# A change to a kernel

A Trainium2 kernel in raw Bass. Each change is traced through the code before it is run; then its result is given, and at the end why.

## The inputs

From the reference program:

~~~python
D_MODEL = 1024
BATCH = 1
SEQ = 256
DEPTH = 2
N_EVEN = (DEPTH + 1) // 2
N_ODD = DEPTH // 2
D_FF = 2816
NORM_EPS = 1e-6
ATTN_HEADS = 8
HEAD_DIM = 64
ATTN_WIDTH = ATTN_HEADS * HEAD_DIM
ROT_DIM = HEAD_DIM // 4
ROPE_THETA = 500000.0
MOBA_BLOCK = 256
MOBA_TOPK = 3
MOBA_Q_CHUNK = 32
LRU_WIDTH = 512
LRU_HEADS = 8
LRU_HEAD_DIM = LRU_WIDTH // LRU_HEADS
LRU_CONV = 4
LRU_C = 8.0
AB_IN = 3 * ATTN_WIDTH + 2 * LRU_WIDTH
AB_OUT = ATTN_WIDTH + LRU_WIDTH
SC_WIDTH = D_MODEL
SC_CONV = 3
DEPTH_2 = 1
GRID_W = 64
CTX_LEN = 256
MIX_WIDTH = D_MODEL
FOURIER_HEAD_DIM = 64
FOURIER_WIDTH = MIX_WIDTH // 4
FOURIER_HEADS = FOURIER_WIDTH // FOURIER_HEAD_DIM
SSD_WIDTH = MIX_WIDTH - FOURIER_WIDTH
SSD_HEAD_DIM = 64
SSD_HEADS = SSD_WIDTH // SSD_HEAD_DIM
SSD_GROUPS = 4
SSD_STATE = 128
GROUP_STATE = SSD_GROUPS * SSD_STATE
CONV_WIDTH = 3
CHUNK = 128
N_MOD = 9
MACARON_WEIGHT = 0.5
EPS = 1e-6
CONV_DIM = GROUP_STATE + SSD_WIDTH + GROUP_STATE
_drawn_inputs = setup_inputs
def setup_inputs(seed=0):
    out = dict(first_inputs(seed))
    for name, value in second_inputs(seed + 1).items():
        if name != "x":
            out[name + "_2"] = value
    return out
def setup_inputs(seed=0):
    import zlib
    import numpy as np
    out = dict(_drawn_inputs(seed))
    spreads = {}
    factors = {'lru_gate_a_b': 27.893,
     'lru_gate_x_b': 8.0,
     'ctx_2': 35.912,
     'ada_b_2': 3.429,
     'ffn1_norm_pre_2': 2.83,
     'ffn1_norm_post_2': 3.506,
     'conv_b_2': 8.0,
     'd_skip_2': 30.123,
     'ffn2_norm_pre_2': 3.141,
     'ffn2_norm_post_2': 3.976,
     'c_ctx_2': 4.283}
    for name, (base, spread) in spreads.items():
        noise = np.random.default_rng([zlib.crc32(name.encode()), seed]).standard_normal(out[name].shape)
        drawn = base * np.exp(spread * noise) if base else spread * noise
        out[name] = jnp.asarray(drawn.astype(out[name].dtype))
    for name, factor in factors.items():
        out[name] = (out[name] * factor).astype(out[name].dtype)
    return out
~~~

## The kernel

This version passes the check below. Parts that the changes do not touch are left out, as marked.

~~~python
from contextlib import ExitStack
import numpy as np
import concourse.bass as bass
from concourse import mybir
F32 = mybir.dt.float32
F32R = mybir.dt.float32r
ACT = mybir.ActivationFunctionType
ALU = mybir.AluOpType
AX = mybir.AxisListType
P = 128
D = 1024
KT = D // P
TOK = 256
TT = TOK // P
LOW = 32
FF = 2816
FS = 256
STEPS = FF // FS
HEADS, HD = 8, 64
HALF_ROT = HD // 8
LRU_W = 512
LT = LRU_W // P
LRU_CONV = 4
LRU_C = 8.0
SC_CONV = 3
SSD_H, SSD_P = 12, 64
SSD_W = SSD_H * SSD_P
SSD_G = 4
GW = SSD_W // SSD_G
HPG = SSD_H // SSD_G
FOURIER = 256
XBC_T = (512 + SSD_W + 512) // P
CM_T, XS_T, BM_T = 0, 4, 10
NDT = 2 * SSD_H
N_MOD = 9
EPS = 1e-6
SLOT = 1024
RING = 6
SLOTS_FFN = 6 * STEPS
ADA_CH = N_MOD * D // 512
ADA_FIRST = 3
PHASES = [("ffn_0", SLOTS_FFN + 4 * ADA_CH), ("ab", 28), ("ffn_1", SLOTS_FFN),
          ("ctx_ffn", SLOTS_FFN), ("ffn_2", SLOTS_FFN), ("sc", 32), ("ctx_mix", 11), ("ffn_3", SLOTS_FFN),
          ("ffn_4", SLOTS_FFN), ("ssd", 31), ("ffn_5", SLOTS_FFN)]
BASE, NSLOT = {}, 0
for _name, _n in PHASES:
    BASE[_name] = NSLOT
    NSLOT += _n
SUB = [name for name, _ in PHASES]
FFNS = [s for s, name in enumerate(SUB) if "ffn" in name]
CTX = [SUB.index("ctx_ffn"), SUB.index("ctx_mix")]
TAIL = CTX[1] + 1
WITH_POST = [s for s, name in enumerate(SUB) if name != "ctx_mix"]
MOD = {CTX[0]: (1, 0, 1, 2), CTX[1]: (1, 3, 4, None), SUB.index("ffn_4"): (0, 0, 1, 2), SUB.index("ssd"): (0, 3, 4, 5),
       SUB.index("ffn_5"): (0, 6, 7, 8)}
SOURCE = {s: max([q for q in range(s) if (q in CTX) == (s in CTX)], default=None) for s in range(len(SUB))}
EARLY = [s for s in range(1, len(SUB)) if SOURCE[s] != s - 1]
READY = [s for s in EARLY if s in FFNS and s - 1 in FFNS]
LEFT = {s: 2 if s in WITH_POST else 0 for s in range(len(SUB))}
NORMS = [("pre", 0, t) for t in range(TT)]
for _s in range(len(SUB)):
    _posts = [("post", _s, t) for t in range(TT)] if _s in WITH_POST else []
    _pres = [("pre", _s + 1, t) for t in range(TT)] if _s + 1 < len(SUB) else []
    NORMS += _pres + _posts if _s + 1 in EARLY else _posts + _pres
NORM_N = {k: i + 1 for i, k in enumerate(NORMS)}
PRE_DMA_N, POST_DMA_N, PRE_MOD_N, POST_MOD_N = {}, {}, {}, {}
# ... lines 67 to 71 left out
X_NEW_N = {s: 2 * TT * (i + 1) for i, s in enumerate(WITH_POST)}
FIRST_N = {}
for _s in range(len(SUB)):
    for _k in (["gu"] if _s in FFNS and _s not in READY else []) + (["dn"] if _s in WITH_POST else []):
        FIRST_N[_k, _s] = max(FIRST_N.values(), default=0) + (1 if _k == "gu" else 3)
LAST = [BASE[name] + dict(PHASES)[name] for name in SUB]
APART = ("sc", "ctx_mix")
MIX_AB, MIX_SC, MIX_SSD = 3, 2, 5
MIX0 = {"ab": 0, "sc": MIX_AB, "ssd": MIX_AB + MIX_SC}
def build(nc, weights, x_in, ctx_in, pre_rows, post_rows, small, mod, out):
    with ExitStack() as stack:
        def sb(name, shape, dt=F32):
            return stack.enter_context(nc.sbuf_tensor(name, shape, dt))
        def sem(name):
            return stack.enter_context(nc.semaphore(name))
        raw = sb("raw", [P, RING, SLOT])
        w_hi = sb("w_hi", [P, RING, SLOT], F32R)
        w_lo = sb("w_lo", [P, RING, SLOT], F32R)
        hT_hi = sb("hT_hi", [P, KT, TOK], F32R)
        hT_lo = sb("hT_lo", [P, KT, TOK], F32R)
        actT_hi = sb("actT_hi", [P, 2, TOK], F32R)
# ... lines 93 to 129 left out
        dn = stack.enter_context(nc.psum_tensor("dn", [P, TT, D], F32))
        gu = stack.enter_context(nc.psum_tensor("gu", [P, TT, 512], F32))
        tp = stack.enter_context(nc.psum_tensor("tp", [P, TT, 512], F32))
        def part(at, *shape):
            n = int(np.prod(shape))
            v = arena[:, at:at + n]
            if len(shape) == 2:
                v = v.rearrange("p (a b) -> p a b", a=shape[0])
            elif len(shape) == 3:
                v = v.rearrange("p (a b c) -> p a b c", a=shape[0], b=shape[1])
            return v
        mod_bias = arena[0:2, 0:N_MOD * D]
# ... lines 142 to 166 left out
        conv_y = part(1024 + 2064, KT, TOK)
        row_one = hT_hi[0:SSD_H, 5, 0:SSD_H]
        row_hi, row_lo = (v[0:SSD_H, 6:8, :] for v in (hT_hi, hT_lo))
        xbc_in = part(0, XBC_T, TOK + 2)
        xbc = part(3612, XBC_T, TOK)
# ... lines 172 to 194 left out
        c_ready, c_split_ready = sem("c_ready"), sem("c_split_ready")
        ada_low, ada_out, ada_biased, ada_stored = sem("ada_low"), sem("ada_out"), sem("ada_biased"), sem("ada_stored")
        mixT_psum, mix_hi, mix_lo = sem("mixT_psum"), sem("mix_hi"), sem("mix_lo")
        ab_evac, xc_ready, gates_done, gates_ready = sem("ab_evac"), sem("xc_ready"), sem("gates_done"), sem("gates_ready")
# ... lines 199 to 216 left out
        ALL_LATE = 16 * (len(late_tiles) + 2)
        def stream_of(s):
            return ctx_x if s in CTX else x
        def dn_bank(b):
            return dn[:, b // 2, (b % 2) * 512:(b % 2) * 512 + 512]
        def any_bank(b):
            return dn_bank(b) if b < 4 else gu[:, b - 4, :] if b < 6 else tp[:, b - 6, :]
        def ada_bank(m):
            return dn_bank(m) if m < ADA_FIRST else tp[:, 1, :]
        def last_act(s):
            return (actT_hi, actT_lo) if s == 0 or s + 1 in READY else (hT_hi, hT_lo)
        def xbc_bank(turn, p):
            return dn_bank(p % 4) if turn else any_bank([4, 5, 0, 1, 2][p])
        def in_bank(s, t, half):
            return gu[:, half, :] if t and SUB[s] in APART else tp[:, half, :]
        def half_of(half):
            return slice(half * D // 2, (half + 1) * D // 2)
# ... lines 234 to 236 left out
        def _(sp):
            def load(n_first, r, it):
                n = n_first + r
                if n >= RING:
                    sp.wait_ge(lo_ready, n - RING + 1 + RING * it)
                sp.dma_start(raw[:, r, :], weights[bass.ts(n + RING * it, P), :]).then_inc(landed[r], 16)
            sp.dma_start(x[:], x_in.rearrange("(t p) d -> p t d", p=P)).then_inc(x_loaded, 16)
            for r in range(RING):
                load(0, r, 0)
            with sp.Fori(0, NSLOT // RING - 1) as it:
                for r in range(RING):
                    load(RING, r, it)
            for t in range(TT):
                sp.wait_ge(x_new, X_NEW_N[len(SUB) - 1] - 2 * TT + 2 * t + 2)
                sp.dma_start(out[t * P:(t + 1) * P, :], x[:, t, :]).then_inc(stored, 16)
            sp.wait_ge(stored, 16 * TT)
        def slot_landed(eng, n, it=0):
            eng.wait_ge(landed[n % RING], 16 * (n // RING + 1) + 16 * it)
        @block.tensor
        def _(pe):
            def transposed(s, t):
                if t and SUB[s] not in APART:
                    pe.wait_ge(hT_lo_ready, 2 * (TT * s + t))
                for half in range(2):
                    pe.wait_ge(xn_ready, 2 * (TT * s + t) + half + 1)
                    for q in range(4):
                        k = 4 * half + q
                        m = pe.transpose(in_bank(s, t, half)[:, q * P:(q + 1) * P], xn[:, t, k * P:(k + 1) * P], ident[:])
                    m.then_inc(hT_psum, 1)
            def hT_there(s, t):
                pe.wait_ge(hT_lo_ready, 2 * (TT * s + t) + 2)
            def half_there(s, t):
                pe.wait_ge(hT_lo_ready, 2 * (TT * s + t) + 1)
            def wide_slot(n, si, tiles, bank, it=0, used=True):
                pe.wait_ge(lo_ready, n + 1 + RING * it)
                r = n % RING
                for kk in range(2):
                    k = 2 * si + kk
                    for t in tiles:
                        for q, (h, w) in enumerate(((hT_hi, w_hi), (hT_lo, w_hi), (hT_hi, w_lo))):
                            m = pe.matmul(bank[:, t, :], h[:, k, t * P:(t + 1) * P],
                                          w[:, r, kk * 512:(kk + 1) * 512],
# ... lines 279 to 282 left out
            def col_slot(n, o):
                pe.wait_ge(lo_ready, n + 1)
                r = n % RING
                for k in range(KT):
                    for q, (h, w) in enumerate(((hT_hi, w_hi), (hT_lo, w_hi), (hT_hi, w_lo))):
                        m = pe.matmul(o, w[:, r, k * P:(k + 1) * P], h[:, k, :],
                                      start=k == 0 and q == 0, stop=k == KT - 1 and q == 2)
                m.then_inc(slot_used, 1)
            def down_slot(n, a_hi, a_lo, k, tiles, start, stop, it=0, used=True):
                pe.wait_ge(lo_ready, n + 1 + RING * it)
                r = n % RING
                for t in tiles:
                    for half in range(2):
                        c = slice(512 * half, 512 * (half + 1))
                        for q, (a, w) in enumerate(((a_hi, w_hi), (a_lo, w_hi), (a_hi, w_lo))):
                            m = pe.matmul(dn[:, t, c], a[:, k, t * P:(t + 1) * P], w[:, r, c],
                                          start=start and q == 0, stop=stop and q == 2)
                        if stop and (half == 0 or not used):
                            m.then_inc(first_tok, 1)
                if used:
                    m.then_inc(slot_used, 1)
            def out_proj(n, order, parts, first=True):
                for i, k in enumerate(order[:-2]):
                    pe.wait_ge(mix_lo, parts[k])
                    down_slot(n + i, hT_hi, hT_lo, k, range(TT), first and i == 0, False)
                for t in range(TT):
                    for i, k in enumerate(order[-2:]):
                        pe.wait_ge(mix_lo, parts[k])
                        down_slot(n + len(order) - 2 + i, hT_hi, hT_lo, k, [t], False, i == 1, used=t == 1)
            def ada_chunk(n, m, it=0, r=0):
                if m >= ADA_FIRST:
                    pe.wait_ge(ada_out, m + ADA_FIRST * it)
                for si in range(4):
                    pe.wait_ge(lo_ready, n + si + 1 + RING * r)
                    for kk in range(2):
                        k = 2 * si + kk
                        for q, w in enumerate((w_hi, w_lo)):
                            mm = pe.matmul(ada_bank(m)[0:64, :], c_split[:, k, :],
                                           w[:, (n + si) % RING, kk * 512:(kk + 1) * 512],
                                           start=k == 0 and q == 0, stop=k == KT - 1 and q == 1)
                    mm.then_inc(slot_used, 1)
            def first_slots(s, n0, between=None):
                transposed(s, 0)
                if between:
                    between()
                half_there(s, 0)
                wide_slot(n0, 0, [0], gu, used=False)
                wide_slot(n0 + 1, 1, [0], gu, used=False)
                hT_there(s, 0)
                transposed(s, 1)
                wide_slot(n0 + 2, 2, [0], gu, used=False)
                m = wide_slot(n0 + 3, 3, [0], gu, used=False)
                if s in FFNS:
                    m.then_inc(first_tok, 1)
                hT_there(s, 1)
                for si in range(4):
                    wide_slot(n0 + si, si, [1], gu)
            def ffn(s, n0):
                c0 = FFNS.index(s) * STEPS
                end = LAST[s] - 2
                def act_transposed(c, it=0, bank=tp[:, 0, :]):
                    pe.wait_ge(act_ready, TT * (c + 1) + TT * it)
                    for t in range(TT):
                        for kk in range(2):
                            m = pe.transpose(bank[:, kk * TOK + t * P:kk * TOK + (t + 1) * P],
                                             act_tok[:, t, kk * P:(kk + 1) * P], ident[:])
                    m.then_inc(actT_psum, 1)
                def gate_up(n, r=0):
                    for si in range(4):
                        wide_slot(n + si, si, range(TT), gu, it=r)
                def down(n, c, first=False, r=0, it=0):
                    pe.wait_ge(actT_lo_ready, c + 1 + it)
                    for kk in range(2):
                        down_slot(n + kk, actT_hi, actT_lo, kk, range(TT), first and kk == 0, False, it=r)
                def step(j, it=0):
                    n = n0 + 4 + 6 * (j - 1)
                    act_transposed(c0 + j - 1, it)
                    gate_up(n, it)
                    if j == 1:
                        if s == TAIL:
                            context_states()
                        if s in EARLY:
                            pe.wait_ge(x_new, X_NEW_N[max(WITH_POST[:WITH_POST.index(s)])])
                    down(n + 4, c0 + j - 1, j == 1, it, it)
                def steps_with_ada(n, j, m, first=False, it=0):
                    r, i2 = 4 * it, 2 * it
                    gate_up(n, r)
                    ada_chunk(n + 4, m, it, r)
                    down(n + 8, c0 + j - 1, first, r, i2)
                    act_transposed(c0 + j, i2)
                    gate_up(n + 10, r)
                    ada_chunk(n + 14, m + 1, it, r)
                    down(n + 18, c0 + j, False, r, i2)
                    act_transposed(c0 + j + 1, i2)
                    ada_chunk(n + 20, m + 2, it, r)
# ... lines 378 to 383 left out
                if s == 0:
                    pe.wait_ge(c_split_ready, 1)
                    for m in range(ADA_FIRST):
                        if m == ADA_FIRST - 1:
                            act_transposed(c0)
                        ada_chunk(n0 + 4 + 4 * m, m)
                    steps_with_ada(n0 + 16, 1, ADA_FIRST, first=True)
                    with pe.Fori(0, STEPS // 2 - 1) as it:
                        steps_with_ada(n0 + 40, 3, 2 * ADA_FIRST, it=it)
# ... lines 393 to 410 left out
                down_slot(end, a_hi, a_lo, 0, [0], False, False, used=False)
                down_slot(end + 1, a_hi, a_lo, 1, [0], False, True, used=False)
                down_slot(end, a_hi, a_lo, 0, [1], False, False)
                down_slot(end + 1, a_hi, a_lo, 1, [1], False, True)
                if s + 1 in READY:
                    hT_there(s + 1, 1)
            def ab(s, n0):
# ... lines 418 to 425 left out
                for gate in range(2):
                    for i in range(LT):
                        m = pe.matmul(dn[:, gate, i * TOK:(i + 1) * TOK], gate_bd[:, gate, i, :], xc[:, i, :],
                                      start=True, stop=True)
                    m.then_inc(gates_done, 1)
                for si in range(4):
# ... lines 432 to 446 left out
                def scores(h):
                    bank = (gu, tp)[(h // 2) % 2][:, h % 2, :]
                    rows = slice(HD * (h % 2), HD * (h % 2) + HD)
                    pe.wait_ge(masked_ready, 3 * (h - 4) + 2) if h >= 4 else pe.wait_ge(qkT_lo, 4)
                    for o, queries, keys in ((bank[:, 0:P], slice(0, P), slice(0, P)),
                                             (bank[:, P:3 * P], slice(P, TOK), slice(0, TOK))):
                        for q, (a, b) in enumerate(((hT_hi, hT_hi), (hT_lo, hT_hi), (hT_hi, hT_lo))):
                            m = pe.matmul(o, a[rows, h // 2, queries], b[rows, HEADS // 2 + h // 2, keys],
                                          start=q == 0, stop=q == 2)
                    m.then_inc(scores_done, 1)
                def weighted(h):
                    pe.wait_ge(expT_ready, h + 1)
                    eT, v = expT[:, h % 2, :], slice(h * HD, (h + 1) * HD)
                    pe.matmul(dn[:, 1, v], eT[:, 0:P], vtok[:, 0, v], start=True, stop=True)
                    pe.matmul(dn[:, 1, 512 + h * HD:512 + (h + 1) * HD], eT[:, P:2 * P], vtok[:, 0, v],
                              start=True, stop=False)
                    m = pe.matmul(dn[:, 1, 512 + h * HD:512 + (h + 1) * HD], eT[:, 2 * P:3 * P], vtok[:, 1, v],
                                  start=False, stop=True)
                    if h == HEADS - 1:
                        m.then_inc(attn_psum, 1)
# ... lines 467 to 501 left out
            def dt_slot(n):
                pe.wait_ge(lo_ready, n + 1)
                r = n % RING
                for t in range(TT):
                    for k in range(KT):
                        for q, (h, w) in enumerate(((hT_hi, w_hi), (hT_lo, w_hi), (hT_hi, w_lo))):
                            m = pe.matmul(tp[:, 0, t * NDT:(t + 1) * NDT], h[:, k, t * P:(t + 1) * P],
                                          w[:, r, k * NDT:(k + 1) * NDT],
                                          start=k == 0 and q == 0, stop=k == KT - 1 and q == 2)
                m.then_inc(slot_used, 1)
# ... lines 512 to 529 left out
            def xbc_slots(n, turn, pairs, pair0):
                for p in range(pairs):
                    if turn and p >= 4:
                        pe.wait_ge(xbc_evac, pair0 + p - 3)
                    if turn == 0 and p == 2:
                        pe.wait_ge(x_new, X_NEW_N[CTX[1] - 1])
                    for q in range(2):
                        col_slot(n + 2 * p + q, xbc_bank(turn, p)[:, q * TOK:(q + 1) * TOK])
                    if p == 1:
                        if turn:
                            pe.wait_ge(wide_ready, 2)
                        log_decays(turn)
            def turned_tile(o, i, t):
                return pe.transpose(o, xbc[:, i, t * P:(t + 1) * P], ident[:])
            def x_tokens():
                for t in range(TT):
                    for i in range(SSD_W // P):
                        m = turned_tile(x_cols[:, t * SSD_W + i * P:t * SSD_W + (i + 1) * P], XS_T + i, t)
                m.then_inc(tokT_psum, 1)
            def ctx_mix(s, n0):
                for t in range(TT):
                    transposed(s, t)
                hT_there(s, 1)
                dt_slot(n0)
                xbc_slots(n0 + 1, 0, 5, 0)
            def context_x_tokens():
                pe.wait_ge(xbc_evac, 5)
                pe.wait_ge(xbc_ready, 3)
                x_tokens()
            def context_b_tokens():
                pe.wait_ge(xbc_ready, 5)
                for t, bank in enumerate((x_cols[:, TT * SSD_W:], tp[:, 1, :])):
                    for i in range(SSD_G):
                        m = turned_tile(bank[:, i * P:(i + 1) * P], BM_T + i, t)
                m.then_inc(tokT_psum, 1)
            def context_states():
                pe.wait_ge(tok_ready, 2 * TT)
                pe.wait_ge(xdt_ready, 2)
                for d in range(2):
                    for g in range(SSD_G):
                        for t in range(TT):
                            m = pe.matmul(dn[:, d, g * 256:g * 256 + GW], bm_tok[:, t, g * P:(g + 1) * P],
                                          x_dt[d][:, t, g * GW:(g + 1) * GW], start=t == 0, stop=t == 1)
                    m.then_inc(state_psum, 1)
                pe.wait_ge(state_ready, 2)
            def ssd(s, n0):
# ... lines 576 to 590 left out
                def context_part(g):
                    if g >= 2:
                        pe.wait_ge(yoff_used, TT * (g - 1))
                    for t in range(TT):
                        for d in range(2):
                            m = pe.matmul((tp, gu)[g % 2][:, t, d * GW:(d + 1) * GW], xbc[:, CM_T + g, t * P:(t + 1) * P],
                                          state0[:, d, g, :], start=True, stop=True)
                    m.then_inc(yoff_psum, 1)
                pe.wait_ge(four_ready, 1)
# ... lines 600 to 607 left out
                for ft in range(2):
                    m = pe.matmul(gu[:, 1, ft * TOK:(ft + 1) * TOK], fourier_bd[:, ft, :], f_T[:, ft, :],
                                  start=True, stop=True)
                m.then_inc(four_psum, 1)
                pe.wait_ge(mix_lo, MIX0["ssd"] + 1)
# ... lines 613 to 616 left out
                def outputs(h):
                    pe.wait_ge(g_ready, h + 1)
                    w, c = decays[h % 3], slice(h * SSD_P, (h + 1) * SSD_P)
                    sums = [[(0, 0), (512, 1)], [(128, 0), (256, 1)]]
                    for t in range(TT):
                        for q, (at, st) in enumerate(sums[t]):
                            m = pe.matmul(dn[:, t, c], w[:, at:at + P], xs_tok[:, st, c], start=q == 0, stop=q == 1)
                    m.then_inc(y_psum, 1)
                def correlations(g):
                    if g >= 2:
                        pe.wait_ge(cb_ready, g - 1)
                    for st in range(TT):
                        m = pe.matmul(tp[:, g % 2, st * TOK:(st + 1) * TOK], xbc[:, BM_T + g, st * P:(st + 1) * P],
                                      xbc[:, CM_T + g, :], start=True, stop=True)
                    m.then_inc(cb_psum, 1)
                def log_rows(h):
                    if h >= 2:
                        pe.wait_ge(arg_ready, h - 1)
                    for q, row in enumerate((row_hi, row_lo)):
                        m = pe.matmul(gu[:, h % 2, :], row_one[:, h:h + 1].broadcast_to([SSD_H, P]),
                                      row.rearrange("p d l -> p (d l)"), start=q == 0, stop=q == 1)
                    m.then_inc(rows_psum, 1)
                pe.wait_ge(row_split, 1)
                log_rows(0)
                correlations(0)
                log_rows(1)
                for h in range(SSD_H):
                    if h % HPG == 0 and h // HPG + 1 < SSD_G:
                        correlations(h // HPG + 1)
                    if h + 2 < SSD_H:
                        log_rows(h + 2)
                    outputs(h)
                pe.wait_ge(y_taken, 1)
                for k in range(2):
                    down_slot(n0 + 23 + k, hT_hi, hT_lo, k, range(TT), k == 0, False)
                for t in range(TT):
                    pe.wait_ge(y_ready, t + 1)
                    for i in range(SSD_W // P):
                        o = tp[:, t, i * P:(i + 1) * P] if i < 4 else gu[:, t, (i - 4) * P:(i - 3) * P]
                        m = pe.transpose(o, y_sum[:, t, i * P:(i + 1) * P], ident[:])
                        if i in (3, 5):
                            m.then_inc(mixT_psum, 1)
                out_proj(n0 + 25, range(2, KT), [MIX0["ssd"] + MIX_SSD] * KT, first=False)
            pe.wait_ge(consts, 16)
            for s, name in enumerate(SUB):
                {"ctx_mix": ctx_mix, "ab": ab, "sc": sc, "ssd": ssd}.get(name, ffn)(s, BASE[name])
        @block.scalar
        def _(act):
            def copy(o, i, done, **kw):
                act.activation(o, i, ACT.Copy, **kw).then_inc(done, 1)
            def upper(n, it=0):
                if n >= NSLOT:
                    return
                slot_landed(act, n, it)
                if n >= RING:
                    act.wait_ge(slot_used, n - RING + 1 + RING * it)
                copy(w_hi[:, n % RING, :], raw[:, n % RING, :], hi_ready)
            def after_slots(n, count, it=0):
                for q in range(count):
                    upper(n + q + RING, it)
            def out_squares(s):
                factor = 0.5 if s in FFNS else 1.0
                for t in range(TT):
                    for half in range(2):
                        if t == 0 or half == 0:
                            act.wait_ge(first_tok, FIRST_N["dn", s] - 2 + 2 * t + half)
                        else:
                            act.wait_ge(slot_used, LAST[s])
                        c = half_of(half)
                        act.activation(xn[:, t, c], dn[:, t, c], ACT.Square, scale=1.0 / (factor * D ** 0.5),
                                       accum_out=ssq[:, 2 + t, half:half + 1]).then_inc(ssq_ready, 1)
            def in_squares(s, tiles=range(TT)):
                for t in tiles:
                    for half in range(2):
                        if SOURCE[s] is not None:
                            act.wait_ge(x_new, X_NEW_N[SOURCE[s]] - 2 * TT + 2 * t + half + 1)
                        else:
                            act.wait_ge(ctx_loaded if s in CTX else x_loaded, 16)
                        c = half_of(half)
                        act.activation(xn[:, t, c], stream_of(s)[:, t, c], ACT.Square, scale=1.0 / D ** 0.5,
                                       accum_out=ssq[:, t, half:half + 1]).then_inc(ssq_ready, 1)
            def in_upper(s, tiles=range(TT)):
                for t in tiles:
                    for half in range(2):
                        act.wait_ge(hT_psum, 2 * (TT * s + t) + half + 1)
                        copy(hT_hi[:, 4 * half:4 * half + 4, t * P:(t + 1) * P],
                             in_bank(s, t, half).rearrange("p (k c) -> p k c", k=4), hT_hi_ready)
            def ada_lower(n, m, r=0):
                act.wait_ge(slot_used, n + RING * r)
                if 0 < m < ADA_FIRST:
                    act.wait_ge(ada_out, m)
                copy(mod_low, ada_bank(m)[LOW:LOW + 2, :], ada_low)
            def ffn(s, n0):
                c0 = FFNS.index(s) * STEPS
                def act_upper(c, it=0, o=actT_hi, bank=tp[:, 0, :]):
                    act.wait_ge(actT_psum, c + 1 + it)
                    copy(o[:, 0:2, :], bank.rearrange("p (k c) -> p k c", k=2), actT_hi_ready)
                def gate(t):
                    act.activation(silu[:, t, :], gu[:, t, 0:FS], ACT.Silu).then_inc(silu_ready, 1)
                def gates(n, r=0):
                    act.wait_ge(slot_used, n + 4 + RING * r)
                    gate(0)
                    gate(1)
# ... lines 720 to 782 left out
            def lru_gates():
                for g, o in enumerate((rgate, igate)):
                    act.wait_ge(gates_done, g + 1)
                    for i in range(LT):
                        act.activation(o[:, i, :], dn[:, g, i * TOK:(i + 1) * TOK], ACT.Sigmoid,
                                       bias=lru_cols[:, i, 5 + g:6 + g]).then_inc(gates_ready, 1)
                act.wait_ge(lru_c_ready, 1)
                act.wait_ge(gates_ready, LT)
                for i in range(LT):
                    act.activation(th[:, i, :], rgate[:, i, :], ACT.Tanh, scale=lru_tmp[:, 6, i:i + 1]).then_inc(lru_tanh, 1)
                for i in range(LT):
                    act.activation(decay[:, i, :], rgate[:, i, :], ACT.Exp, scale=lru_tmp[:, 7, i:i + 1]).then_inc(lru_decay, 1)
            def ab(s, n0):
# ... lines 796 to 800 left out
                for t in range(TT):
                    copy(qk[:, t, 0:HEADS, :], gu[:, t, :].rearrange("p (h d) -> p h d", h=HEADS), ab_evac, scale=HD ** -0.5)
                act.wait_ge(ada_stored, 16 * (ADA_CH // ADA_FIRST))
                for pair in range(2):
                    after_slots(n0 + 4 + 2 * pair, 2)
# ... lines 806 to 824 left out
                for which, bank in enumerate((tp, gu)):
                    for half in range(2):
                        act.wait_ge(qkT_psum, 2 * which + half + 1)
                        k = HEADS // 2 * which + 2 * half
                        copy(hT_hi[:, k:k + 2, :], bank[:, half, :].rearrange("p (a c) -> p a c", a=2), qkT_hi)
                act.wait_ge(lru_ratio, 1)
                act.activation(th[:, :, :], th[:, :, :], ACT.Sqrt).then_inc(lru_root, 1)
                def turned(h):
                    act.wait_ge(expT_psum, h + 1)
                    copy(expT[:, h % 2, :], dn[:, 0, (h % 2) * 512:(h % 2) * 512 + 3 * P], expT_ready)
# ... lines 835 to 843 left out
                act.wait_ge(rec_ready, 1)
                copy(hT_hi[:, 4:8, :], gelu[:, :, :], mix_hi)
                for t in range(TT):
                    act.wait_ge(mixT_psum, t + 1)
                    copy(hT_hi[:, 0:4, t * P:(t + 1) * P], tp[:, t, :].rearrange("p (k c) -> p k c", k=4), mix_hi)
                after_slots(n0 + 20, 6)
            def sc(s, n0):
                for i in range(KT):
# ... lines 852 to 855 left out
                    if i < KT - 1:
                        after_slots(n0 + 3 * i, 3)
                    if i == 4 and s + 1 in EARLY:
                        in_squares(s + 1)
                act.wait_ge(slot_used, n0 + 3 * KT)
# ... lines 861 to 870 left out
                def convolved(p):
                    act.wait_ge(conv_done, pair0 + p + 1)
                    for q in range(2):
                        i = tile0 + 2 * p + q
                        m = act.activation(xbc[:, i, :], xbc[:, i, :], ACT.Silu, bias=ssd_cols[:, i, 3:4])
                    m.then_inc(xbc_ready, 1)
# ... lines 877 to 902 left out
            def x_tokens(turn):
                act.wait_ge(tokT_psum, 2 * turn + 1)
                for t in range(TT):
                    copy(xs_tok[:, t, :], x_cols[:, t * SSD_W:(t + 1) * SSD_W], tok_ready)
            def ctx_mix(s, n0):
                dt_and_conv(0, n0, 5, 0, XS_T)
            def context_b_tokens():
                act.wait_ge(tokT_psum, 2)
                for t, bank in enumerate((x_cols[:, TT * SSD_W:], tp[:, 1, :])):
                    copy(bm_tok[:, t, :], bank, tok_ready)
            def context_states():
                for d in range(2):
                    act.wait_ge(state_psum, d + 1)
                    copy(state0[:, d, :, :], dn[:, d, :].rearrange("p (g c) -> p g c", g=SSD_G)[:, :, 0:GW], state_ready)
# ... lines 917 to 982 left out
        def _(dve):
            steps = [0]
            def then(ins):
                steps[0] += 1
                ins.then_inc(dve_step, 1)
                dve.wait_ge(dve_step, steps[0])
            def rest(n, it=0):
                if n >= NSLOT:
                    return
                dve.wait_ge(hi_ready, n + 1 + RING * it)
                r = n % RING
                dve.tensor_tensor(w_lo[:, r, :], raw[:, r, :], w_hi[:, r, :].bitcast(F32),
                                  ALU.subtract).then_inc(lo_ready, 1)
            def after_slots(n, count, it=0):
                for q in range(count):
                    rest(n + q + RING, it)
            def lower(o, i, hi, done):
                dve.tensor_tensor(o, i, hi.bitcast(F32), ALU.subtract).then_inc(done, 1)
            def post_normalised(s, t, half):
                dve.wait_ge(rstd_ready, NORM_N["post", s, t])
                if s in MOD:
                    dve.wait_ge(post_mod, POST_MOD_N[s])
                else:
                    dve.wait_ge(row_post, POST_DMA_N[s])
                c = half_of(half)
                then(dve.scalar_tensor_tensor(xn[:, t, c], dn[:, t, c], rstd[:, 2 + t:3 + t], post_row[:, c],
                                              ALU.mult, ALU.mult))
            def added(s, t, half):
                xt = stream_of(s)[:, t, half_of(half)]
                dve.tensor_tensor(xt, xt, xn[:, t, half_of(half)], ALU.add).then_inc(x_new, 1)
            def residual(s, tiles=range(TT)):
                for t in tiles:
                    for half in range(2):
                        post_normalised(s, t, half)
                        added(s, t, half)
            def to_next(s):
                residual(s, [0])
                for half in range(2):
                    post_normalised(s, 1, half)
                normalised(s + 1, [0])
                for half in range(2):
                    added(s, 1, half)
                in_lower(s + 1, [0])
                normalised(s + 1, [1])
                in_lower(s + 1, [1])
# ... lines 1028 to 1042 left out
            def in_lower(s, tiles=range(TT)):
                for t in tiles:
                    for half in range(2):
                        c = (slice(None), slice(4 * half, 4 * half + 4), slice(t * P, (t + 1) * P))
                        dve.wait_ge(hT_hi_ready, 2 * (TT * s + t) + half + 1)
                        lower(hT_lo[c], in_bank(s, t, half).rearrange("p (k c) -> p k c", k=4), hT_hi[c], hT_lo_ready)
            def log1p(tiles):
                u, s1, s2, acc = tiles
                then(dve.tensor_scalar(s1, u, 2.0, None, ALU.add))
                then(dve.reciprocal(s2, s1))
                then(dve.tensor_tensor(s1, u, s2, ALU.mult))
                then(dve.tensor_tensor(s2, s1, s1, ALU.mult))
                then(dve.tensor_scalar(acc, s2, 1.0 / 17, None, ALU.mult))
                for k in range(15, 2, -2):
                    then(dve.scalar_tensor_tensor(acc, acc, 1.0 / k, s2, ALU.add, ALU.mult))
                then(dve.scalar_tensor_tensor(acc, acc, 1.0, s1, ALU.add, ALU.mult))
            def split_c():
                dve.wait_ge(c_ready, 1)
                dve.wait_ge(halves, 2)
                for v in range(2):
                    then(dve.tensor_copy(c_split[:, :, v], silu_c[:, v, :]))
                    m = dve.tensor_tensor(c_split[:, :, LOW + v], silu_c[:, v, :], c_split[:, :, v].bitcast(F32), ALU.subtract)
                m.then_inc(c_split_ready, 1)
            def ada_sum(m, group, it=0):
                dve.wait_ge(ada_low, m + 1 + ADA_FIRST * it)
                if group:
                    dve.wait_ge(ada_biased, group + it)
                at = m % ADA_FIRST * 512
                dve.tensor_tensor(mod_sum[:, at:at + 512], ada_bank(m)[0:2, :], mod_low, ALU.add).then_inc(ada_out, 1)
            def ffn(s, n0):
                c0 = FFNS.index(s) * STEPS
                def act_lower(c, it=0, o=(actT_hi, actT_lo), bank=tp[:, 0, :]):
                    dve.wait_ge(actT_hi_ready, c + 1 + it)
                    lower(o[1][:, 0:2, :], bank.rearrange("p (k c) -> p k c", k=2), o[0][:, 0:2, :], actT_lo_ready)
                def gated(c, t, it=0):
                    dve.wait_ge(silu_ready, TT * c + t + 1 + TT * it)
                    dve.tensor_tensor(act_tok[:, t, :], silu[:, t, :], gu[:, t, FS:512], ALU.mult).then_inc(act_ready, 1)
                def gates(c, it=0):
                    gated(c, 0, it)
                    gated(c, 1, it)
# ... lines 1083 to 1145 left out
            def ab(s, n0):
# ... lines 1147 to 1155 left out
                dve.tensor_scalar(lru_tmp[:, 7, :], lru_tmp[:, 5, :], -LRU_C, None, ALU.mult).then_inc(lru_c_ready, 1)
                after_slots(n0, 4)
                dve.wait_ge(ada_stored, 16 * (ADA_CH // ADA_FIRST))
                then(dve.memset(lx[:, :, 0:LRU_CONV - 1], 0.0))
                after_slots(n0 + 4, 4)
                dve.wait_ge(ab_evac, 4)
                for j in range(LRU_CONV):
                    for i in range(LT):
                        src, w = lx[:, i, j:j + TOK], lru_cols[:, i, j:j + 1]
                        if j == 0:
                            m = dve.tensor_scalar(xc[:, i, :], src, w, lru_cols[:, i, 4:5], ALU.mult, ALU.add)
                        else:
                            m = dve.scalar_tensor_tensor(xc[:, i, :], src, w, xc[:, i, :], ALU.mult, ALU.add)
                    if j < LRU_CONV - 1:
                        then(m)
                    else:
                        m.then_inc(xc_ready, 1)
                after_slots(n0 + 8, 5)
                dve.wait_ge(lru_decay, LT)
                then(dve.tensor_tensor(rgate[:, :, :], decay[:, :, :], decay[:, :, :], ALU.mult))
                dve.scalar_tensor_tensor(th[:, :, :], rgate[:, :, :], 1.0, th[:, :, :], ALU.add, ALU.mult).then_inc(lru_ratio, 1)
                after_slots(n0 + 13, 3)
                then(dve.tensor_tensor(igate[:, :, :], igate[:, :, :], xc[:, :, :], ALU.mult))
                dve.wait_ge(ab_evac, 8)
                half = [qk[:, :, :, q * HALF_ROT:(q + 1) * HALF_ROT] for q in range(2)]
                turn = [rope[:, :, q, :].unsqueeze(2).broadcast_to([P, TT, 2 * HEADS, HALF_ROT]) for q in range(2)]
                tmp = [v.rearrange("p (n t h d) -> p n t h d", n=2, t=TT, h=2 * HEADS) for v in (rope_t, rope_u)]
                for q in range(2):
                    for c in range(2):
                        m = dve.tensor_tensor(tmp[q][:, c], half[q], turn[c], ALU.mult)
                then(m)
                dve.tensor_tensor(half[0], tmp[0][:, 0], tmp[1][:, 1], ALU.subtract)
                dve.tensor_tensor(half[1], tmp[1][:, 0], tmp[0][:, 1], ALU.add).then_inc(roped, 1)
                after_slots(n0 + 16, 4)
                for which, bank in enumerate((tp, gu)):
                    for half in range(2):
                        k = HEADS // 2 * which + 2 * half
                        dve.wait_ge(qkT_hi, 2 * which + half + 1)
                        lower(hT_lo[:, k:k + 2, :], bank[:, half, :].rearrange("p (a c) -> p a c", a=2), hT_hi[:, k:k + 2, :], qkT_lo)
                def recurrence():
                    dve.wait_ge(lru_root, 1)
                    then(dve.tensor_tensor(igate[:, :, :], igate[:, :, :], th[:, :, :], ALU.mult))
                    for i in range(LT):
                        m = dve.tensor_tensor_scan(rgate[:, i, :], decay[:, i, :], igate[:, i, :], 0.0, ALU.mult, ALU.add)
                    then(m)
                    dve.tensor_tensor(gelu[:, :, :], gelu[:, :, :], rgate[:, :, :], ALU.mult).then_inc(rec_ready, 1)
                for h in range(HEADS):
                    if h == 4:
                        recurrence()
                    bank = (gu, tp)[(h // 2) % 2][:, h % 2, :]
                    dve.wait_ge(scores_done, h + 1)
                    if h >= 2:
                        dve.wait_ge(exp_ready, h - 1)
                    for t, c in enumerate((slice(0, P), slice(P, 3 * P))):
                        dve.tensor_tensor_reduce(masked[:, h % 2, c], bank[:, c], causal[:, c], 1.0, -3.0e38,
                                                 ALU.add, ALU.max, soft[:, 0, h, t:t + 1]).then_inc(masked_ready, 1)
                    dve.wait_ge(masked_ready, 3 * h + 2)
                    dve.tensor_scalar(soft[:, 1, h, :], soft[:, 0, h, :], -1.0, None, ALU.mult).then_inc(masked_ready, 1)
                dve.wait_ge(mix_hi, 1)
                lower(hT_lo[:, 4:8, :], gelu[:, :, :], hT_hi[:, 4:8, :], mix_lo)
                dve.wait_ge(exp_ready, HEADS)
                then(dve.reciprocal(soft[:, 3, :, :], soft[:, 2, :, :]))
                dve.wait_ge(attn_psum, 1)
                for t in range(TT):
                    m = dve.tensor_tensor(attn[:, t, :].rearrange("p (h d) -> p h d", h=HEADS),
                                          dn[:, 1, t * 512:(t + 1) * 512].rearrange("p (h d) -> p h d", h=HEADS),
                                          soft[:, 3, :, t].unsqueeze(2).broadcast_to([P, HEADS, HD]), ALU.mult)
                m.then_inc(attn_ready, 1)
                for t in range(TT):
                    c = (slice(None), slice(0, 4), slice(t * P, (t + 1) * P))
                    dve.wait_ge(mix_hi, 2 + t)
                    lower(hT_lo[c], tp[:, t, :].rearrange("p (k c) -> p k c", k=4), hT_hi[c], mix_lo)
                after_slots(n0 + 20, 6)
            def sc(s, n0):
                then(dve.memset(cx[:, :, 0:SC_CONV - 1], 0.0))
                for i in range(KT):
# ... lines 1232 to 1245 left out
                    if i < KT - 1:
                        after_slots(n0 + 3 * i, 3)
                    if i == 4 and s + 1 in EARLY:
                        normalised(s + 1)
                for half in range(2):
                    c = (slice(None), slice(4 * half, 4 * half + 4))
                    dve.wait_ge(mix_hi, MIX0["sc"] + half + 1)
                    lower(hT_lo[c], conv_y[c], hT_hi[c], mix_lo)
                after_slots(n0 + 3 * KT - 3, 3 + KT - 2)
            def dt_and_conv(turn, n0, pairs, pair0, tile0, after):
# ... lines 1256 to 1263 left out
                def both(v):
                    return v.rearrange("p (t h) -> p t h", t=TT)
# ... lines 1266 to 1295 left out
            def heads_of(v):
                return v.rearrange("p (h d) -> p h d", d=SSD_P)
            def x_times(w):
                for d in range(2):
                    for t in range(TT):
                        m = dve.tensor_tensor(heads_of(x_dt[d][:, t, :]), heads_of(xs_tok[:, t, :]),
                                              w[:, t, d * SSD_H:(d + 1) * SSD_H].unsqueeze(2).broadcast_to([P, SSD_H, SSD_P]), ALU.mult)
                    m.then_inc(xdt_ready, 1)
            def ctx_mix(s, n0):
                def decay_arguments():
                    dve.wait_ge(p_ready, 1)
                    dve.tensor_tensor(exp_p[:, :, :], pcol[:, 2, :].unsqueeze(1).broadcast_to([P, TT, NDT]),
                                      pcol[:, 0:2, :], ALU.subtract).then_inc(p_arg, 1)
                    normalised(TAIL)
                dt_and_conv(0, n0, 5, 0, XS_T, decay_arguments)
                in_lower(TAIL, [1])
            def ssd(s, n0):
# ... lines 1313 to 1323 left out
                for g in range(SSD_G):
                    if g == 1:
                        dve.wait_ge(mix_hi, MIX0["ssd"] + 1)
                        lower(hT_lo[:, 0:2, :], gu[:, 1, :].rearrange("p (f c) -> p f c", f=2), hT_hi[:, 0:2, :], mix_lo)
                    dve.wait_ge(yoff_psum, g + 1)
                    for t in range(TT):
# ... lines 1330 to 1338 left out
                def masked_cb(g):
                    dve.wait_ge(cb_psum, g + 1)
                    if g:
                        dve.wait_ge(g_ready, HPG * g)
                    cb = tp[:, g % 2, :]
                    dve.tensor_tensor(cb_m[:, 0:256], cb[:, 0:256], tri[:, 0, 0, :], ALU.mult)
                    dve.tensor_tensor(cb_m[:, 256:384], cb[:, 384:512], tri[:, 0, 1, P:], ALU.mult)
                    dve.tensor_tensor(cb_m[:, 384:512], cb[:, 0:128], tri[:, 1, 0, 0:P], ALU.mult)
                    dve.tensor_tensor(cb_m[:, 512:768], cb[:, 256:512], tri[:, 1, 1, :], ALU.mult).then_inc(cb_ready, 1)
                def arguments(h):
                    dve.wait_ge(rows_psum, h + 1)
                    if h >= 3:
                        dve.wait_ge(y_psum, h - 2)
                    w, b = decays[h % 3], gu[:, h % 2, :]
                    for at, c, d, st in ((0, slice(0, 256), 0, 0), (256, slice(128, 256), 0, 1),
                                         (384, slice(256, 384), 1, 0), (512, slice(256, 512), 1, 1)):
                        m = dve.tensor_scalar(w[:, at:at + c.stop - c.start], b[:, c], pcol[:, st, d * SSD_H + h:d * SSD_H + h + 1],
                                              0.0, ALU.subtract, ALU.min)
                    m.then_inc(arg_ready, 1)
# ... lines 1358 to 1388 left out
                for t in range(TT):
                    c = slice(t * P, (t + 1) * P)
                    dve.wait_ge(mix_hi, MIX0["ssd"] + 2 + 2 * t)
                    lower(hT_lo[:, 2:6, c], tp[:, t, :].rearrange("p (k c) -> p k c", k=4), hT_hi[:, 2:6, c], mix_lo)
                    dve.wait_ge(mix_hi, MIX0["ssd"] + 3 + 2 * t)
                    lower(hT_lo[:, 6:8, c], gu[:, t, 0:TOK].rearrange("p (k c) -> p k c", k=2), hT_hi[:, 6:8, c], mix_lo)
# ... lines 1395 to 1422 left out
        def _(pool):
            steps = [0]
            def then(ins):
                steps[0] += 1
                ins.then_inc(pool_step, 1)
                pool.wait_ge(pool_step, steps[0])
            def inverse_root(kind, s, t):
                eps = EPS / 0.25 if kind == "post" and s in FFNS else EPS
                c = slice(t + (2 if kind == "post" else 0), t + (2 if kind == "post" else 0) + 1)
                pool.wait_ge(ssq_ready, 2 * NORM_N[kind, s, t] - 1)
                pool.tensor_scalar(ms[:, c], ssq[:, c, 0], eps, None, ALU.add).then_inc(pool_step, 1)
                pool.wait_ge(ssq_ready, 2 * NORM_N[kind, s, t])
                steps[0] += 1
                pool.wait_ge(pool_step, steps[0])
                then(pool.tensor_tensor(ms[:, c], ms[:, c], ssq[:, c, 1], ALU.add))
                pool.tensor_tensor(rstd[:, c], ms[:, c], neg_half[:, 0:1], ALU.pow).then_inc(rstd_ready, 1)
            def mod_vector(v, q):
                return mod[v, q * D:(q + 1) * D].partition_broadcast(P)
            def rows_in(s):
                pool.dma_start(pre_row[:], pre_rows[s, :].partition_broadcast(P)).then_inc(row_pre, 16)
                if s in MOD:
                    v, shift, scale, _ = MOD[s]
                    pool.dma_start(shift_row[:], mod_vector(v, shift)).then_inc(row_pre, 16)
                    pool.dma_start(mod_row[:], mod_vector(v, scale)).then_inc(row_pre, 16)
                    pool.wait_ge(row_pre, PRE_DMA_N[s])
                    then(pool.tensor_scalar(mod_row[:], mod_row[:], 1.0, None, ALU.add))
                    pool.tensor_tensor(pre_row[:], pre_row[:], mod_row[:], ALU.mult).then_inc(pre_mod, 1)
                    pool.wait_ge(pre_mod, PRE_MOD_N[s])
            def rows_out(s):
                pool.dma_start(post_row[:], post_rows[s, :].partition_broadcast(P)).then_inc(row_post, 16)
                if s in MOD:
                    v, _, _, gate = MOD[s]
                    pool.dma_start(mod_row[:], mod_vector(v, gate)).then_inc(row_post, 16)
                    pool.wait_ge(row_post, POST_DMA_N[s])
                    pool.tensor_tensor(post_row[:], post_row[:], mod_row[:], ALU.mult).then_inc(post_mod, 1)
                    pool.wait_ge(post_mod, POST_MOD_N[s])
            def pre_roots(s):
                for t in range(TT):
                    inverse_root("pre", s, t)
            def ada_group(g):
                pool.wait_ge(ada_out, ADA_FIRST * (g + 1))
                if g:
                    pool.wait_ge(ada_stored, 16 * g)
                cols = slice(g * ADA_FIRST * 512, (g + 1) * ADA_FIRST * 512)
                pool.tensor_tensor(mod_out, mod_sum, mod_bias[:, cols], ALU.add).then_inc(ada_biased, 1)
                pool.wait_ge(ada_biased, g + 1)
                pool.dma_start(mod[:, cols], mod_out).then_inc(ada_stored, 16)
# ... lines 1470 to 1472 left out
            for s, name in enumerate(SUB):
# ... lines 1474 to 1507 left out
                if s == 0:
                    ada_group(ADA_CH // ADA_FIRST - 1)
                    pool.wait_ge(ada_stored, 16 * (ADA_CH // ADA_FIRST))
def wide(w):
    return w.reshape(KT // 2, 2, P, 512).transpose(0, 2, 1, 3).reshape(KT // 2 * P, SLOT)
def columns(w):
    return w.reshape(KT, P, -1, P).transpose(2, 1, 0, 3).reshape(-1, SLOT)
def narrow(w):
    slot = np.zeros((P, SLOT), np.float32)
    slot[:, :KT * NDT] = w.reshape(KT, P, NDT).transpose(1, 0, 2).reshape(P, KT * NDT)
    return slot
def swiglu_slots(w_gate, w_up, w_down):
    slots = []
    for j in range(STEPS):
        c = slice(j * FS, (j + 1) * FS)
        slots.append(wide(np.concatenate([w_gate[:, c], w_up[:, c]], axis=1)))
        if j:
            slots.append(w_down[(j - 1) * FS:j * FS])
    slots.append(w_down[(STEPS - 1) * FS:])
    return slots
def mixed_columns(w, which):
    return np.concatenate([columns(w[:, c:c + P]) for c in which])
def kernel(x, ffn1_w_gate, ffn1_w_up, ffn1_w_down, ffn2_w_gate, ffn2_w_up, ffn2_w_down, norm_pre,
# ... lines 1531 to 1571 left out
    def pairs(w):
        bd = np.zeros((P, len(w) // 2, P), np.float32)
        for h in range(len(w)):
            at = slice(HD * (h % 2), HD * (h % 2) + HD)
            bd[at, h // 2, at] = w[h]
        return bd
    def tiles(v):
        return np.moveaxis(v.reshape(*v.shape[:-1], -1, P), (-1, -2), (0, 1))
# ... lines 1580 to 1611 left out
    aps = {name: nc.dram_tensor("in_" + name, v.shape, F32, kind="ExternalInput").ap() for name, v in arrays.items()}
    mod = nc.dram_tensor("mod", [2, N_MOD * D], F32, kind="Internal").ap()
    out = nc.dram_tensor("out", [TOK, D], F32, kind="ExternalOutput").ap()
# ... lines 1615 to 1620 left out
~~~

## The check

Each version is built for the chip and then run in the instruction-level simulator with its race detector on. The run must end, and the outputs must be finite and agree with the reference within bounds. A version can fail by a data race, a semaphore race, a deadlock, NaN or inf, wrong values, a read of memory that it has not written, or a refusal by the build. The simulator fills memory that was never written with NaN and refuses most reads of bytes that still belong to an earlier tile. The race detector takes semaphore waits and drains, with what follows from them, as order. Queue order serves between TensorE's matmuls and transposes, except in the row-tile case below; on another engine it does not order a compute instruction's write after an earlier compute instruction's read, whatever the distance. It also counts as data races, when nothing orders them, two engines on one PSUM bank and 32-partition quadrant, reads included; two matmuls from different row tiles of one tiling mode into one bank and quadrant; and two Pool instructions in which different Q7 cores both read or both write the same 16 partitions, the cores being counted from each operand's start partition. A wait on an engine's compute instruction covers its earlier compute instructions. Most reads of SBUF or PSUM bytes last written under another tensor's name are refused, padding included.

## Change 1, to the kernel above

~~~diff
--- before.py
+++ after.py
@@ -12,6 +12,7 @@
 KT = D // P
 TOK = 256
 TT = TOK // P
+WARM = 18
 LOW = 32
 FF = 2816
 FS = 256
@@ -321,6 +322,9 @@
                                            w[:, (n + si) % RING, kk * 512:(kk + 1) * 512],
                                            start=k == 0 and q == 0, stop=k == KT - 1 and q == 1)
                     mm.then_inc(slot_used, 1)
+            def keep_warm(count, o=tp[:, 1, :]):
+                for _ in range(count):
+                    pe.matmul(o, hT_hi[:, 2, 0:P], hT_hi[:, 2:4, :].rearrange("p k c -> p (k c)")[:, 0:o.shape[1]], start=True, stop=True)
             def first_slots(s, n0, between=None):
                 transposed(s, 0)
                 if between:
@@ -659,6 +663,10 @@
                 out_proj(n0 + 25, range(2, KT), [MIX0["ssd"] + MIX_SSD] * KT, first=False)
             pe.wait_ge(consts, 16)
             for s, name in enumerate(SUB):
+                if s and s not in EARLY:
+                    if s == 1:
+                        pe.wait_ge(ada_out, ADA_CH)
+                    keep_warm(WARM)
                 {"ctx_mix": ctx_mix, "ab": ab, "sc": sc, "ssd": ssd}.get(name, ffn)(s, BASE[name])
         @block.scalar
         def _(act):
@@ -1186,12 +1194,12 @@
                 then(m)
                 dve.tensor_tensor(half[0], tmp[0][:, 0], tmp[1][:, 1], ALU.subtract)
                 dve.tensor_tensor(half[1], tmp[1][:, 0], tmp[0][:, 1], ALU.add).then_inc(roped, 1)
-                after_slots(n0 + 16, 4)
                 for which, bank in enumerate((tp, gu)):
                     for half in range(2):
                         k = HEADS // 2 * which + 2 * half
                         dve.wait_ge(qkT_hi, 2 * which + half + 1)
                         lower(hT_lo[:, k:k + 2, :], bank[:, half, :].rearrange("p (a c) -> p a c", a=2), hT_hi[:, k:k + 2, :], qkT_lo)
+                after_slots(n0 + 16, 4)
                 def recurrence():
                     dve.wait_ge(lru_root, 1)
                     then(dve.tensor_tensor(igate[:, :, :], igate[:, :, :], th[:, :, :], ALU.mult))
~~~

### Trace

1. Hunks.
 - `WARM = 18`, a constant.
 - `keep_warm(count, o=tp[:, 1, :])`: PE matmuls that write tp bank 1 and read hT_hi[:, 2:4, :].
 - PE sublayer loop: for `s and s not in EARLY`, 18 such matmuls; at s == 1, first `pe.wait_ge(ada_out, ADA_CH)`.
 - DVE in ab: `after_slots(n0 + 16, 4)` moves from before the four qkT `lower` calls to after them. It touches w_lo, hi_ready and lo_ready.

2. Which s? SUB is ffn_0, ab, ffn_1, ctx_ffn, ffn_2, sc, ctx_mix, ffn_3, ffn_4, ssd, ffn_5 (0 to 10), with CTX = [3, 6]. SOURCE[3] is None, SOURCE[4] = 2, SOURCE[6] = 3 and SOURCE[7] = 5, so EARLY = [3, 4, 6, 7] and READY = [3, 4]. Warm matmuls run before s = 1, 2, 5, 8, 9, 10.

3. Operands legal? The stationary operand is [128, 128] and the moving one is 2 x 256 = 512 contiguous columns. `o.shape[1]` is 512, so the output is 512 fp32, or 2048 bytes, exactly one bank. The Trainium skill (PSUM page) allows one bank per matmul. Both inputs are F32R in SBUF, as in `wide_slot`. start=True overwrites, and its bit clearing stays in tp bank 1.

4. Who wrote hT_hi[:, 2:4] first? At s = 1, `in_upper(0)` did, for both tiles and halves. `first_slots` makes PE pass `hT_there(s, t)`; hT_lo_ready comes from `in_lower`, which waited on hT_hi_ready. The same name covers the bytes. `last_act` writes at most [:, 0:2], and the rows in hT_hi used by ssd are k = 5 to 7, so k = 2 and 3 stay clear of both.

5. Can a later writer overtake the warm reads? `in_upper(s)` waits `hT_psum` at 2 * (TT * s + t) + half + 1, incremented by PE transposes issued after keep_warm. The Trainium skill (TensorE page) states that matmuls complete in program order, so this wait covers the reads. Closed.

6. Is tp bank 1 still being read at s = 1? Its last reader is the ada chain: ACT `ada_lower` copies it, then DVE `ada_sum` waits ada_low and increments ada_out. Chunks: 3 up front, 3 in the first steps_with_ada, and 3 x 4 trips = 12, so 18 = ADA_CH. The new wait at 18 covers m = 17 and, through ada_low, ACT.

7. Could that wait deadlock? `ada_sum(17)` needs ada_low 18 and ada_biased 5. The DVE placement is left out. However, `transposed(1, 0)` half 1 already overwrote tp bank 1 behind only xn_ready, and xn_ready's producer, `normalised`, is left out. Were ada_sum(17) later than the first ab transposes, the passing code would have destroyed its input. Pool's `ada_group(4)` needs ada_out 15 and ada_stored 64, none of it from PE in ab. No printed line closes a cycle.

8. s = 2, after ab: the last tp bank 1 readers are the ACT mix copy at t = 1 and the DVE `lower` at t = 1, which gives mix_lo 3 = MIX_AB. out_proj waits `parts[k]` before using k 0 to 3; the ab call is left out, but its reads of tile 1 need that third increment. The tile-1 reads of hT_hi/hT_lo depend on it, so PE is past both readers.

9. s = 10, after ssd: `out_proj(..., [MIX0["ssd"] + MIX_SSD] * KT)` waits 5 + 5 = 10. The ssd lowers are 1 + 4 = 5, each after its mix_hi. All tp readers are finished.

10. s = 5, 8, 9 follow ffns. Tile-1 input transposes in tp bank 1 are read by in_upper and in_lower before `hT_there(s, 1)`. `act_transposed` defaults to bank 0; if the left-out tail uses bank 1, its readers precede the actT_lo_ready needed by the final down slots. In TAIL, bm_tok copies from bank 1 are covered by `pe.wait_ge(tok_ready, 2 * TT)`. These boundaries hold on the printed lines.

11. Moved DVE slots: `after_slots(n0 + 16, 4)` makes w_lo for n0+22 to n0+25. Earlier calls 4 + 4 + 5 + 3 = 16 reach n0+21. ab has 28 slots, 8 of them the output projection, so the inputs are n0 to n0+19. PE can therefore reach the qkT transposes without the moved slots.

12. ACT or SP stalled by the move? `upper(n0+25)` needs a landing whose load waits lo_ready n0+20; n0+22 is already available. Its slot_used n0+20 comes from input slots. ACT can thus reach the qkT copies and give qkT_hi, and DVE proceeds. PE `scores` waits qkT_lo, not the moved slots. No cycle.

13. Did the moved instructions order anything? `rest` waits hi_ready with unchanged counts, and lo_ready increments keep their order. Each `lower` has its own qkT_hi wait, and that follows roped, which covers the rope reads. out_proj waits lo_ready per slot, so its w_lo reads stay covered.

14. Forecast: no fault found. The riskiest access is the first warm write to tp bank 1 after ffn_0, closed by `pe.wait_ge(ada_out, ADA_CH)`. The residue is the left-out ffn tails and aliases. The version should pass.

Verdict before the run: it passes the check (chance of passing: 86 in 100).

### Result

The version passed the check.

## Why change 1 passed

A near version failed with a data race:

~~~text
PsumBankConflict: PSUM bank conflict (core 0): PE WRITE(tp) and the earlier DVE READ(tp) both use PSUM bank 7, partitions 0-31, and nothing orders them: the earlier instruction is DVE instruction #206 and engine PE is only synchronized with DVE instructions through #202.
Prior Instruction I-8131 : DVE TensorTensor wait:S[ada_biased]>=R[DVE_tmp_8038] out=[dt.float32@arena_set+10240:[[13580, 2], [1, 512]]] in=[dt.float32@tp_set+512:[[1024, 2], [1, 512]], dt.float32@mod_row_set+480:[[1024, 2], [1, 512]]] op=AluOpType.add  update:S[ada_out]++1
[cut]
~~~

From that version to this one:

~~~diff
--- before.py
+++ after.py
@@ -665,4 +665,6 @@
             for s, name in enumerate(SUB):
                 if s and s not in EARLY:
+                    if s == 1:
+                        pe.wait_ge(ada_out, ADA_CH)
                     keep_warm(WARM)
                 {"ctx_mix": ctx_mix, "ab": ab, "sc": sc, "ssd": ssd}.get(name, ffn)(s, BASE[name])
~~~

The place most likely to break is the first warm matmul after `ffn_0`. `keep_warm` writes `tp[:, 1, :]`, and `ada_bank(m)` is the same bank for every m from `ADA_FIRST` on. With dn holding banks 0 to 3 and gu 4 and 5, that is PSUM bank 7.

The near version lacked only the two lines at s == 1. Its message names the DVE TensorTensor that reads two partitions at `tp_set+512` and updates `ada_out`: an `ada_sum`. Its output at `arena_set+10240` is likely the third 512-column part of `mod_sum`, so likely m = 17. PE was synchronized only through DVE #202 and the reader is #206.

Program order on PE places the warm write after its own ada matmuls, but not after DVE's read of them. `pe.wait_ge(ada_out, ADA_CH)` waits for 18, which all 18 sums must reach. Each sum waits on `ada_low`, so ACT's copy out of the bank is covered too.

Before the change the next bank-7 writes on PE were ab's transposes behind `xn_ready`, likely incremented by DVE later than the sums.

The rule comes from the message and the check. The PSUM page of the Trainium skill agrees that two engines on one bank and quadrant collide on the chip.

The trace in hindsight. The forecast was right. Step 6 decided it: 3 + 3 + 3 x 4 = 18 = `ADA_CH`, and the wait covers DVE's read and, through `ada_low`, ACT's copy. The near run confirms that this wait is needed.

Recounted: 16 slots reach n0+21 and the moved call makes n0+22 to n0+25 (step 11); `upper(n0+25)` and its load need n0+20 (step 12); `mix_lo` 10 (step 9).

Step 7 rested on the unseen place of `ada_sum(17)` and on `normalised`, step 8 on the left-out ab call of `out_proj`, and step 10 on the left-out ffn tails. The pass settles these doubts for the simulator: neither a deadlock at the new wait nor a conflict at the other five boundaries appeared.

To carry over. When filler matmuls are added at a phase boundary, list every other engine's last read or write of the PSUM bank they write, and find a PE wait before the filler that covers it. A wait that guards only the next real instruction comes too late.
